# A change to a kernel

A Trainium2 kernel in raw Bass. Each change is traced through the code before it is run; then its result is given, and at the end why.

## The inputs

From the reference program:

~~~python
D_MODEL = 1024
BATCH = 1
SEQ = 256
DEPTH = 4
DEC_BATCH = 8
DEC_SEQ = 8
PAST_LEN = 2048
PAGE_SIZE = 128
N_MIXERS = 3
N_SGU_LAYERS = (DEPTH + 2) // 3
N_RET_LAYERS = (DEPTH + 1) // 3
N_GLA_LAYERS = DEPTH // 3
SGU_CHUNK = 128
SGU_WIDTH = D_MODEL
SGU_GROUPS = 4
RET_HEADS = 4
RET_DK = D_MODEL // RET_HEADS
RET_DV = 2 * D_MODEL // RET_HEADS
RET_CHUNK = 128
ROPE_BASE = 10000.0
GLA_HEADS = 4
GLA_DK = D_MODEL // 2 // GLA_HEADS
GLA_DV = D_MODEL // GLA_HEADS
GLA_GATE_RANK = 16
GLA_TAU = 16.0
GLA_CHUNK = 64
PEER_HEADS = 8
PEER_NKEYS = 128
PEER_EXPERTS = PEER_NKEYS * PEER_NKEYS
PEER_QDIM = 256
PEER_TOPK = 16
PEER_BLOCK = 256
DN_ALPHA = (2.0 * DEPTH) ** 0.25
DN_BETA = (8.0 * DEPTH) ** -0.25
LN_EPS = 1e-5
kernel_name = 'hybrid_sgu_retnet_gla_peer_step'
F32 = jnp.float32
~~~

The reference program's inputs, by name, type and shape:

~~~text
x_prompt: float32 [1, 256, 1024]
x_sample: float32 [8, 8, 1024]
state_ret: float32 [1, 8, 4, 256, 512]
state_gla: float32 [1, 8, 4, 128, 256]
sgu_w_in: float32 [2, 1024, 2048]
sgu_b_in: float32 [2, 2048]
sgu_v_g: float32 [2, 1024]
sgu_v_b: float32 [2, 1024]
sgu_w_s: float32 [2, 4, 128, 128]
sgu_b_s: float32 [2, 4, 128]
sgu_w_out: float32 [2, 1024, 1024]
ret_w_in: float32 [1, 1024, 6144]
ret_gn_g: float32 [1, 2048]
ret_w_out: float32 [1, 2048, 1024]
gla_w_in: float32 [1, 1024, 3088]
gla_w_a2: float32 [1, 16, 512]
gla_b_a: float32 [1, 512]
gla_rms_g: float32 [1, 256]
gla_w_out: float32 [1, 1024, 1024]
peer_w_q: float32 [4, 1024, 2048]
peer_keys_a: float32 [4, 128, 128]
peer_keys_b: float32 [4, 128, 128]
peer_u: float32 [4, 16384, 1024]
peer_v: float32 [4, 16384, 1024]
ln_g: float32 [4, 2, 1024]
ln_b: float32 [4, 2, 1024]
~~~

## The kernel

This version passes the check below. Parts that the changes do not touch are left out, as marked.

~~~python
from collections import namedtuple
import math
from contextlib import ExitStack, contextmanager
import numpy as np
import concourse.bass as bass
from concourse import mybir
F32 = mybir.dt.float32
F16 = mybir.dt.float16
U32 = mybir.dt.uint32
ALU = mybir.AluOpType
ACT = mybir.ActivationFunctionType
AX = mybir.AxisListType.X
D = 1024
KT = D // 128
PROMPT, NB, LS = 256, 8, 8
SAMPLE = NB * LS
T = PROMPT + SAMPLE
ROWS = [128, 128, SAMPLE]
TILES = [(0, 128), (128, 128), (256, SAMPLE)]
DEPTH = 4
PAST = 2048
H = 4
EPS = 1e-5
ALPHA = (2.0 * DEPTH) ** 0.25
# ... lines 25 to 39 stand in the diff
Job = namedtuple("Job", "col kind dest func bias scale width")
Side = namedtuple("Side", "signals load mask biases scalar vector tensor store")
Norm = namedtuple("Norm", "centre scaled squares deviation high sums offset")
# ... lines 43 to 45 left out
def shape_constants():
# ... lines 47 to 68 left out
    for i, (t0, n) in enumerate(TILES):
# ... lines 70 to 78 left out
    rows = np.ones((128, 1), f)
    return {
# ... lines 81 to 89 left out
        "c_levels": np.ascontiguousarray(np.stack(levels).astype(f).transpose(1, 0, 2)),
        "c_start": (rows * start[None]).astype(f),
        "c_dec": (rows[:, None] * dec[None]).astype(f),
# ... lines 93 to 98 stand in the diff
    def phase(*names):
        handles = [nc.alloc_semaphore(f"{n}_{nc.next_id()}") for n in names]
        with nc.Block() as block:
# ... lines 102 to 104 left out
    def linker(eng, sem):
        n = [0]
        def link(ins):
            n[0] += 1
            ins.then_inc(sem, 1)
            eng.wait_ge(sem, n[0])
        return link
    root = ExitStack()
    def sb(name, shape, dt=F32, ctx=root):
        return ctx.enter_context(nc.sbuf_tensor(f"{name}_{nc.next_id()}", shape, dt))
    ps = root.enter_context(nc.psum_tensor("ps", [128, 8, 512], F32))
    x_T = sb("x_T", [128, KT, T])
# ... lines 117 to 119 left out
    ident = sb("ident", [128, 128])
    mean_w = sb("mean_w", [128, 128])
    ln_T = sb("ln_T", [128, 2, DEPTH, 2, KT])
    ones = sb("ones", [1, 128])
    w_ones = sb("w_ones", [1, 128])
    eps = sb("eps", [128, 1])
# ... lines 126 to 131 stand in the diff
        pieces = [(i, t0, r, q) for i, (t0, r) in enumerate(TILES) for q in range(KT // 4)]
        def turned(n, r):
            return ps[:, n % 2, :].rearrange("p (j t) -> p j t", j=4)[:, :, 0:r]
        @block.sync
        def _(sp):
            sp.dma_start(ident[:], io["c_ident"]).then_inc(s.loaded, 16)
            sp.dma_start(x_tok[:, 0:2, :], io["x_prompt"].rearrange("b (i p) d -> p (b i) d", p=128)
                         ).then_inc(s.loaded, 16)
            sp.dma_start(x_tok[0:SAMPLE, 2, :], io["x_sample"].rearrange("b l d -> (b l) d")
                         ).then_inc(s.loaded, 16)
            sp.dma_start(ones[:], io["c_ones"]).then_inc(s.ln, 16)
# ... lines 143 to 146 left out
        def _(dve):
# ... lines 148 to 152 left out
            for n, (i, t0, r, q) in enumerate(pieces):
                dve.wait_ge(s.hi, n + 1)
                at = (slice(None), slice(4 * q, 4 * q + 4), slice(t0, t0 + r))
                nc.vector.tensor_tensor(x_lo[at], turned(n, r), x_hi[at], ALU.subtract).then_inc(s.tp_used, 1)
        @block.tensor
        def _(pe):
            pe.wait_ge(s.loaded, 48)
            for n, (i, t0, r, q) in enumerate(pieces):
                if n >= 2:
                    pe.wait_ge(s.tp_used, n - 1)
# ... lines 163 to 168 left out
            nc.tensor.transpose(ps[:, 2, 0:128], ln_rows[:], ident[:]).then_inc(s.tp, 1)
        @block.scalar
        def _(act):
            for n, (i, t0, r, q) in enumerate(pieces):
                at = (slice(None), slice(4 * q, 4 * q + 4), slice(t0, t0 + r))
                act.wait_ge(s.tp, n + 1)
                nc.scalar.copy(x_T[at], turned(n, r))
                nc.scalar.copy(x_hi[at], turned(n, r)).then_inc(s.hi, 1)
            act.wait_ge(s.tp, len(pieces) + 1)
            nc.scalar.copy(ln_T[:].rearrange("p m l w k -> p (m l w k)"), ps[:, 2, 0:128])
    def norm(layer, which, y_scale, sq, sd):
        def gain(k):
# ... lines 181 to 183 left out
        def centre(dve, s):
            for e in range(2):
# ... lines 186 to 190 left out
                nc.vector.scalar_tensor_tensor(out=x_T[:, f, PROMPT:T], in0=x_T[:, f, PROMPT:T],
                                               scalar=ALPHA * y_scale,
                                               in1=ps[:, 4, 256 * e:256 * e + 256].rearrange("p (b t) -> p b t", b=4),
                                               op0=ALU.mult, op1=ALU.add).then_inc(s.n_sum, 1)
            dve.wait_ge(s.n_mean, 1)
            for m in range(KT // 2):
                two = x_T[:, 2 * m:2 * m + 2, :]
                mean = ps[:, 5, 0:T].rearrange("p (o t) -> p o t", o=1).to_broadcast([128, 2, T])
                nc.vector.tensor_tensor(two, two, mean, ALU.subtract).then_inc(s.n_cen, 1)
# ... lines 200 to 221 left out
        def high(act, s, dst=x_hi):
            for k in range(KT):
                act.wait_ge(s.n_w, k + 1)
                nc.scalar.activation(dst[:, k, :], x_T[:, k, :], ACT.Identity, bias=shift(k)).then_inc(s.n_hi, 1)
# ... lines 226 to 236 left out
        def offset(pool, s):
            pool.wait_ge(s.n_lo, KT)
            nc.gpsimd.tensor_tensor(x_T[:], x_T[:], ln_T[:, 1, layer, which, :].rearrange("p (k o) -> p k o", o=1)
                                    .to_broadcast([128, KT, T]), ALU.add).then_inc(s.n_x, 1)
# ... lines 241 to 243 left out
    def project_in(w, jobs, layer, side=None, spaced=False):
# ... lines 245 to 252 left out
        with ExitStack() as ctx, phase(*arrivals, "w_hi", "w_lo", "lo_pool", "scaled", "pad", "out", "out_used",
                                       *NORM_SIGNALS, *(side.signals if side else ())) as (block, s):
            nm = None
            if layer:
                sq = sb("sq", [128, KT, T], ctx=ctx)
                sd = sb("sd", [128, T], ctx=ctx)
                nm = norm_of_experts(layer - 1, sq, sd)
# ... lines 260 to 263 left out
            w_hi = sb("w_hi", [128, 2, KT, GROUP], F16, ctx=ctx)
            w_lo = sb("w_lo", [128, 2, KT, GROUP], F16, ctx=ctx)
# ... lines 266 to 289 left out
            def _(pool):
                if nm:
                    for m in range(2, PARTS):
                        at = (slice(None), 0, tiles_of(m), slice(0, jobs[0].width))
# ... lines 294 to 416 left out
    def job(col, kind, dest, func=None, bias=None, scale=1.0, width=GROUP):
# ... lines 418 to 423 left out
            w_hi = sb("w_hi", [128, 4, D], F16, ctx=ctx)
            w_lo = sb("w_lo", [128, 4, D], F16, ctx=ctx)
# ... lines 426 to 584 left out
    def recurrent(kd, width, chunks, att, qc, qm, kp, km, dec, v, gate_T, gain, centre, s_in, state_in, state_out_p,
# ... lines 586 to 596 left out
        at = {u: n for n, u in enumerate(units)}
        et = width // 128
        with ExitStack() as ctx, phase(*(f"in{m}" for m in range(S0)), *(f"o{m}" for m in range(S1)), "first", "p_out", "kv",
# ... lines 600 to 714 left out
            def _(dve):
# ... lines 716 to 740 left out
                def moments(h):
# ... lines 742 to 750 left out
                    else:
                        link(nc.vector.tensor_tensor(ms[:, h, :], mv[:, h, :, 0], mv[:, h, :, 0], ALU.mult))
                        ins = nc.vector.tensor_tensor(ms[:, h, :], ms[:, h, :], mv[:, h, :, 1], ALU.add)
                    ins.then_inc(s.var, 1)
                def factors(h):
                    dve.wait_ge(s.std, h + 1)
                    ins = nc.vector.reciprocal(rs[:, h, :], sd[:, h, :])
                    if centre:
                        link(ins)
                        ins = nc.vector.scalar_tensor_tensor(out=off[:, h, :], in0=mv[:, h, :, 0], scalar=-1.0,
# ... lines 761 to 891 left out
                gain = sb("gain", [128, 16], ctx=ctx)
# ... lines 893 to 978 left out
    def gla(j, layer):
        with ExitStack() as cg:
# ... lines 981 to 983 left out
            with ExitStack() as ctx:
# ... lines 985 to 992 left out
                gain = sb("gain", [128, 8], ctx=ctx)
                with ExitStack() as cq:
# ... lines 995 to 1005 left out
                    with phase("loaded", "step", "z", "z_sb", "az", "ez", "l1", "cum", "dif", "mag", "ex", "lev", "sc",
# ... lines 1007 to 1036 left out
                        def _(pe):
# ... lines 1038 to 1042 left out
                            for n, (lv, i) in enumerate(units):
                                t0, r = TILES[i]
# ... lines 1045 to 1065 left out
                        def _(act):
# ... lines 1067 to 1076 left out
                            for lv in range(1, LEVELS):
# ... lines 1078 to 1083 left out
                                nc.scalar.activation(ex[:, p], dif[:, p], ACT.Exp, scale=-1.0 / 16).then_inc(s.ex, 1)
# ... lines 1085 to 1087 left out
                            nc.scalar.activation(ex[:, p], dif[:, p], ACT.Exp, scale=-1.0 / 16).then_inc(s.ex, 1)
                            act.wait_ge(s.ex, LEVELS - 1)
                            nc.scalar.activation(dif[:, 1 - p], cum[:], ACT.Exp, scale=1.0 / 16).then_inc(s.ex, 1)
# ... lines 1091 to 1102 left out
                        def _(dve):
                            link = linker(dve, s.step)
# ... lines 1105 to 1116 left out
                            def spread(lv):
                                size = 2 ** lv
                                a = cum[:].rearrange("p h (n c) -> p (h n) c", c=size)
                                o = dif[:, lv % 2].rearrange("p h (n c) -> p (h n) c", c=size)
                                mid = a[:, :, size // 2 - 1:size // 2].to_broadcast([128, H * T // size, size])
                                nc.vector.tensor_tensor(o, a, mid, ALU.subtract).then_inc(s.dif, 1)
                            def spread_last():
# ... lines 1124 to 1129 left out
                                for h in range(H):
                                    a = cum[:, h, PROMPT:T].rearrange("p (n c) -> p n c", c=LS)
                                    ins = nc.vector.tensor_tensor(o[:, h, PROMPT:T].rearrange("p (n c) -> p n c", c=LS),
# ... lines 1133 to 1135 left out
                            def gather(lv):
                                for n, (l2, i) in enumerate(units):
                                    if l2 != lv:
                                        continue
                                    t0, r = TILES[i]
# ... lines 1141 to 1189 left out
                recurrent(1, 256, [(0, 0, 64), (0, 64, 128), (1, 0, 64), (1, 64, 128)], att, qc,
                          qm[:].rearrange("p h k g j r -> p h k g (j r)"), kp, km, dec, v, g_T, gain, False, s_in,
                          io["state_gla"][j], out[4][j], out[5][j], io["gla_w_out"][j], w_slots)
            project_out(io["gla_w_out"][j], g_T, 8, layer, w_slots)
# ... lines 1194 to 1252 stand in the diff
                if len(shape) == 1:
                    return flat
                return flat.rearrange(f"p ({' '.join(names)}) -> p {' '.join(names)}",
                                      **dict(zip(names[1:], shape[1:])))
            def words(*shape):
                n = math.prod(shape)
                taken[0] += n
                return folded(behind[:, taken[0] - n:taken[0]], shape)
# ... lines 1261 to 1267 left out
            cand = words(2, PK, PK)
            cand2 = words(2, PK, PK)
            hot_ij = halves(4, PK, PK)
            pick = words(9, PH, PK)
            keys = words(2, NK)
            keys_no = words(NK)
# ... lines 1274 to 1276 left out
            best = words(2, PK)
            ci = words(2, PK).bitcast(U32)
            ij = words(4, PK).bitcast(U32)
# ... lines 1280 to 1286 stand in the diff
            def heads_of(i):
                return slice(0, per_row(i) * PH // 2)
            def lo_ready(eng, n):
                if by_pool(n):
                    eng.wait_ge(s.lo_pool, pool_count[n] + 1)
                else:
# ... lines 1293 to 1310 stand in the diff
                    if kind == "q":
                        src = query_block(layer, c)
                    elif kind == "u":
                        src = io["peer_uT"][layer * NK + c]
                    else:
                        src = io["peer_v"][layer * NK + c].rearrange("e (k d) -> e k d", d=128)
                    sp.dma_start(raw[:, n % RING], src).then_inc(raw_sem[n % RING], 16)
# ... lines 1318 to 1324 stand in the diff
            def _(act):
                def high(n):
                    p = n % RING
                    if n >= RING:
                        act.wait_ge(raw_sem[p], 16 * (n // RING))
                    if by_pool(n):
                        nc.scalar.activation(raw[:, p], raw[:, p], ACT.Copy, scale=scale_of(n)).then_inc(s.scaled, 1)
                        act.wait_ge(s.scaled, pool_count[n] + 1)
                    if n >= RING:
                        act.wait_ge(s.blk, n - RING + 1)
                    if by_pool(n):
                        nc.scalar.copy(b_hi[:, p], raw[:, p]).then_inc(s.hi, 1)
# ... lines 1337 to 1362 stand in the diff
                        act.wait_ge(s.sc, m + 1)
                        n = 2 * per_row(i)
                        nc.scalar.copy(sc[:, m, 0:n],
                                       ps[:, score_bank(m), 0:NK * n].rearrange("p (e n) -> p e n", e=n)
                                       ).then_inc(s.sc_sb, 1)
                def exponentials():
                    for i in range(3):
                        gate = pick[:, 3 * i + 2, heads_of(i)]
                        act.wait_ge(s.shift, 3 * (PH // 2 - 1) + i + 1)
# ... lines 1372 to 1383 stand in the diff
                nm.squares(act, s)
                high(2)
                nm.deviation(act, s)
                nm.high(act, s)
                for n in range(total):
                    kind = order[n][0]
                    if kind == "q":
                        query(n)
                    if n == first_u + EXP_AT:
# ... lines 1393 to 1407 stand in the diff
                        p = n % RING
                        pool.wait_ge(s.hi, n + 1)
                        nc.gpsimd.tensor_tensor(b_lo[:, p], raw[:, p], b_hi[:, p], ALU.subtract
                                                ).then_inc(s.lo_pool, 1)
            @block.tensor
            def _(pe):
                def feature_block(n, bank):
                    p = n % RING
                    dst = ps[:, bank, 0:T]
                    pe.wait_ge(s.hi, n + 1)
                    for k in range(KT):
                        if n == 0:
                            pe.wait_ge(s.n_lo, k + 1)
                        nc.tensor.matmul(dst, b_hi[:, p, k, :], x_hi[:, k, :], start=(k == 0), stop=False)
                        nc.tensor.matmul(dst, b_hi[:, p, k, :], x_lo[:, k, :], start=False, stop=False)
                    lo_ready(pe, n)
                    for k in range(KT):
                        last = nc.tensor.matmul(dst, b_lo[:, p, k, :], x_hi[:, k, :], start=False,
# ... lines 1426 to 1450 stand in the diff
                        if m >= 6:
                            pe.wait_ge(s.sc_sb, m - 5)
                        for e in range(4):
                            row, col = (0, NK * e) if i < 2 else (SAMPLE * (e // 2), NK * (e % 2))
                            last = nc.tensor.matmul(ps[row:row + r, score_bank(m), col:col + NK],
                                                    q_T[:, 4 * g + e, t0:t0 + r], keys[:, e % 2, :], start=True,
# ... lines 1457 to 1486 stand in the diff
                    kind, c = order[n]
                    if kind == "q":
                        if n >= 2:
# ... lines 1490 to 1509 stand in the diff
                def low(n):
                    p = n % RING
                    dve.wait_ge(s.hi, n + 1)
                    nc.vector.scalar_tensor_tensor(out=b_lo[:, p].rearrange("p k e -> p (k e)"),
# ... lines 1514 to 1523 stand in the diff
                        last = nc.vector.max(out=v_of(jj)[:, 0:8], in_=src(jj))
                    link(last)
                    for jj in range(n):
# ... lines 1527 to 1538 left out
                def choose(g, i):
# ... lines 1540 to 1560 left out
                    ids = idf[:, 0:2 * nh].rearrange("p (h n) k -> p h n k", n=2)
                    for n in range(2):
                        rows = [128, nh * PK, PK]
# ... lines 1564 to 1573 left out
                    for n in range(2):
                        nc.vector.tensor_reduce(pick[:, 3 * i + n, heads], hot_ij[:, 2 * n:2 * n + nh], AX, ALU.add)
# ... lines 1576 to 1610 stand in the diff
                    for i in range(3):
# ... lines 1612 to 1631 stand in the diff
            yield_layers[layer % 3](layer // 3, layer)
            peer(layer)
        with ExitStack() as ctx, phase(*NORM_SIGNALS, "tp", "out0", "out1", "stored") as (block, s):
# ... lines 1635 to 1637 left out
            nm = norm_of_experts(DEPTH - 1, sq, sd)
# ... lines 1639 to 1649 left out
            def _(act):
# ... lines 1651 to 1653 left out
                for i in range(3):
                    act.wait_ge(s.tp, 1 + i)
                    nc.scalar.copy(*half_of(i, 0)).then_inc(s.out0, 1)
# ... lines 1657 to 1667 left out
            def _(sp):
                for i in range(3):
                    sp.wait_ge(s.out0, i + 1)
                    sp.wait_ge(s.out1, i + 1)
                    dst = out[0][0, 128 * i:128 * i + 128, :] if i < 2 else out[1].rearrange("b l d -> (b l) d")
                    sp.dma_start(dst, y_tok[0:ROWS[i], i, :]).then_inc(s.stored, 16)
# ... lines 1674 to 1678 left out
def kernel(**inputs):
# ... lines 1680 to 1695 left out
    io = {n[3:]: nc.dram_tensor(n, v.shape, mybir.dt.from_np(v.dtype), kind="ExternalInput").ap()
# ... lines 1697 to 1701 left out
~~~

## The check

Each version is built for the chip and then run in the instruction-level simulator with its race detector on. The run must end, and the outputs must be finite and agree with the reference within bounds. A version can fail by a data race, a semaphore race, a deadlock, NaN or inf, wrong values, a read of memory that it has not written, or a refusal by the build. The simulator fills memory that was never written with NaN and refuses most reads of bytes that still belong to an earlier tile.

## Change 1, to the kernel above

~~~diff
--- before.py
+++ after.py
@@ -25,15 +25,17 @@
 GROUP = 512
 LEVELS = 7
 PH, PK, NK = 8, 16, 128
-HALF = NK // 2
 RING = 3
-REUSE = 4
 ORDER = (2, 0, 1)
 GT = 8
-GROUPS = T // GT
-CHOOSE_AT = 72
+GROUPS = PROMPT // GT
+CHOOSE_AT = 67
 POOL_TO = 72
 EXP_AT, TURN_AT, LISTS_AT = 50, 51, 53
+GATES_AT = 56
+PICKS = PH * PK * SAMPLE // 128
+CHUNK = 16
+BUFS = 6
 U_SCALE, V_SCALE, G_SCALE = 64.0, 16.0, 16.0
 W_SCALE = 64.0
 LOWEST = -3.0e38
@@ -93,6 +95,8 @@
         "c_ident": np.eye(128, dtype=f),
         "c_iota": (rows * np.arange(NK)[None]).astype(f),
         "c_ones": np.ones((1, 128), f),
+        "c_tok": (np.arange(128) % SAMPLE).astype(f)[:, None],
+        "c_pair": (V_SCALE * (np.arange(128)[:, None] % SAMPLE == np.arange(SAMPLE)[None, :])).astype(f),
     }
 def build(nc, io, out):
     @contextmanager
@@ -126,6 +130,7 @@
     warm = sb("warm", [128, 1])
     y_eps = sb("y_eps", [128, 2])
     x_spill = nc.dram_tensor("x_spill", [128, KT, T], F32, kind="Internal").ap()
+    h_dram = nc.dram_tensor("h_dram", [128, NK, SAMPLE], F32, kind="Internal").ap()
     with ExitStack() as start_ctx, phase("loaded", "ln", "tp", "tp_used", "hi") as (block, s):
         x_tok = sb("x_tok", [128, 3, D], ctx=start_ctx)
         ln_rows = sb("ln_rows", [128, 128], ctx=start_ctx)
@@ -1194,59 +1199,72 @@
     def query_block(layer, n):
         return io["peer_w_q"][layer][:, NK * n:NK * n + NK].rearrange("(k p) n -> p k n", p=128)
     def peer(layer):
-        order = [("q", n) for n in range(2 * PH)]
-        order += [("u", c) for c in range(HALF)] + [("u", c) for c in range(HALF + REUSE, NK)]
-        for k in range(REUSE):
-            order += [("v", HALF - REUSE + k), ("u", HALF + k)]
-        order += [("v", c) for c in range(HALF - REUSE)] + [("v", c) for c in range(HALF, NK)]
+        order = [("q", n) for n in range(2 * PH)] + [("u", c) for c in range(NK)] + [("v", c) for c in range(NK)]
         total = len(order)
-        first_u, last_u = 2 * PH, order.index(("u", HALF + REUSE - 1))
-        u_order = [c for kind, c in order if kind == "u"]
-        v_order = [c for kind, c in order if kind == "v"]
-        def slot(c):
-            return c if c < HALF else c - REUSE
+        first_u, first_v = 2 * PH, 2 * PH + NK
         def by_pool(n):
-            return n < POOL_TO
+            if n < POOL_TO:
+                return True
+            return (n - POOL_TO) % 2 == 0 if n < first_v else (n - first_v) % 4 == 3
         pool_count = [sum(by_pool(m) for m in range(n)) for n in range(total + 1)]
-        start_1, start_2 = first_u + HALF, last_u + 1
-        after = {}
-        for j in range(GROUPS):
-            after.setdefault(start_1 + j * 56 // GROUPS, []).append(j)
-            after.setdefault(start_2 + j * 56 // GROUPS, []).append(GROUPS + j)
-        G_BANKS = ((7, 0, 1), (7, 5, 6))
-        SCORE_BANKS = (0, 1, 2, 3, 4, 7)
-        H_BANK = 5
+        after = {first_u + GATES_AT + 2 * j: j for j in range(GROUPS)}
+        made = [GATES_AT + 2 * j + 1 for j in range(GROUPS)]
+        first_gated = made[0]
+        G_BANKS = (0, 2, 6)
+        SCORE_BANKS = (0, 1, 2, 3, 6, 7)
+        H_BANK = 4
         score_after = {4 * g + 5: g for g in range(PH // 2)}
-        slots = NK - REUSE
+        elem_at = {first_v + 5 + q: q for q in range(PICKS)}
+        add_at = {first_v + 16 + q * 27 // 16: q for q in range(PICKS)}
+        row_at = {n + 1: q + BUFS for n, q in add_at.items() if q + BUFS < PICKS}
+        def gated(c):
+            return GT * sum(m <= c for m in made)
         def score_bank(m):
             return SCORE_BANKS[m % 6]
-        def group_bank(j):
-            return G_BANKS[j // GROUPS][j % 3]
+        def group(j):
+            return ps[:, G_BANKS[j % 3]:G_BANKS[j % 3] + 2, :].rearrange("p b (t a) -> p (b t) a", a=NK)
         with ExitStack() as ctx, phase("raw0", "raw1", "raw2", "scaled", "hi", "lo_pool", "lo_vec", "blk", "q_used",
                                        "gelu", "loaded", "sc", "sc_sb", "step", "shift", "exp", "ready", "tp", "tp_used",
                                        "gates", "low", "eq", "hot", "grp", "mult", "w_hi", "w_lo", "spill",
+                                       "rest", "gated", "ids", "acc", "gain", "h_out0", "h_out1",
+                                       *(f"el{m}" for m in range(PICKS // 8)), *(f"row{m}" for m in range(BUFS)),
                                        *NORM_SIGNALS) as (block, s):
-            acts = sb("acts", [128, slots, T], ctx=ctx)
+            acts = sb("acts", [128, NK, PROMPT], ctx=ctx)
             b_hi = sb("b_hi", [128, RING, KT, 128], F16, ctx=ctx)
             b_lo = sb("b_lo", [128, RING, KT, 128], F16, ctx=ctx)
-            w_hi = sb("w_hi", [128, RING, T], F16, ctx=ctx)
-            w_lo = sb("w_lo", [128, RING, T], F16, ctx=ctx)
+            w_hi = sb("w_hi", [128, RING, PROMPT], F16, ctx=ctx)
+            w_lo = sb("w_lo", [128, RING, PROMPT], F16, ctx=ctx)
             iota = sb("iota", [128, NK, 2], F16, ctx=ctx)
-            lists_T = sb("lists_T", [128, 3, T], F16, ctx=ctx)
+            lists_T = sb("lists_T", [128, 3, PROMPT], F16, ctx=ctx)
+            fresh = sb("fresh", [128, RING, PROMPT], ctx=ctx)
+            stage = sb("stage", [128, 2, CHUNK, SAMPLE], ctx=ctx)
+            own = sb("own", [128, 2, D], ctx=ctx)
+            acc = sb("acc", [128, D], ctx=ctx)
+            ids_row = sb("ids_row", [128, PICKS], U32, ctx=ctx)
+            ids_el = sb("ids_el", [128, PICKS], U32, ctx=ctx)
+            gate_s = sb("gate_s", [128, PICKS], ctx=ctx)
+            h_s = sb("h_s", [128, PICKS], ctx=ctx)
+            pair = sb("pair", [128, SAMPLE], ctx=ctx)
+            tok = sb("tok", [128, 1], ctx=ctx)
             raw_sem = (s.raw0, s.raw1, s.raw2)
-            nm = norm(layer, 0, W_SCALE, acts[:, HALF:HALF + KT, :], acts[:, HALF - 1, :])
-            spare = x_T[:].rearrange("p k t -> p (k t)").bitcast(F16)
-            used = [0]
-            def half_words(n):
-                used[0] += n
-                return spare[:, used[0] - n:used[0]]
-            ea_T = half_words(T)
+            h_out = (s.h_out0, s.h_out1)
+            el_sem = (s.el0, s.el1, s.el2, s.el3, s.el4, s.el5, s.el6, s.el7)
+            row_sem = (s.row0, s.row1, s.row2, s.row3, s.row4, s.row5)
+            flat = acts[:].rearrange("p a t -> p (a t)")
+            nm = norm(layer, 0, W_SCALE, flat[:, 0:KT * T].rearrange("p (k t) -> p k t", k=KT),
+                      flat[:, KT * T:(KT + 1) * T])
+            x_flat = x_T[:].rearrange("p k t -> p (k t)")
+            spare, own_half = x_flat.bitcast(F16), own[:].rearrange("p b d -> p (b d)").bitcast(F16)
+            ea_T = spare[:, 0:PROMPT]
             eb_T, gh_T, gl_T = (lists_T[:, m, :] for m in range(3))
-            hot_b = half_words(2 * GT * NK).rearrange("p (g t k e) -> p g t k e", g=2, t=GT // 2, e=2)
-            hot = half_words(GT * HALF).rearrange("p (t k e) -> p t k e", t=GT // 2, e=2)
-            hot_hi = half_words(2 * GT * HALF).rearrange("p (g t k e) -> p g t k e", g=2, t=GT // 2, e=2)
-            hot_lo = half_words(2 * GT * HALF).rearrange("p (g t k e) -> p g t k e", g=2, t=GT // 2, e=2)
-            behind = acts[:, CHOOSE_AT:slots, :].rearrange("p a t -> p (a t)")
+            def one_hots(flat_half, n):
+                return flat_half.rearrange("p (g t k e) -> p g t k e", g=n, t=GT // 2, e=2)
+            hot_b = one_hots(spare[:, PROMPT:PROMPT + 2 * GT * NK], 2)
+            hot = one_hots(spare[:, PROMPT + 2 * GT * NK:PROMPT + 3 * GT * NK], 1)[:, 0]
+            hot_hi, hot_lo = (one_hots(own_half[:, 2 * GT * NK * m:2 * GT * NK * (m + 1)], 2) for m in range(2))
+            rows = [own[:, 0, :], own[:, 1, :], x_flat[:, 0:D], x_flat[:, D:2 * D]]
+            rows += [stage[:, m].rearrange("p c t -> p (c t)") for m in range(2)]
+            behind = acts[:, CHOOSE_AT:NK, :].rearrange("p a t -> p (a t)")
             taken = [0]
             def folded(flat, shape):
                 names = "abc"[:len(shape)]
@@ -1280,7 +1298,7 @@
             ijf = halves(4, PK)
             tot = words(3, PH)
             inv = words(3, PH)
-            gt_T = words(T)
+            gt_T = words(PROMPT)
             dsts = (ea_T, eb_T, gt_T)
             def per_row(i):
                 return 2 if i < 2 else 1
@@ -1293,18 +1311,18 @@
                     eng.wait_ge(s.lo_vec, n - pool_count[n] + 1)
             def scale_of(n):
                 return V_SCALE if order[n][0] == "v" else U_SCALE
-            def spread(x, width, t):
-                return x[:, t].rearrange("p (t o e) -> p t o e", o=1, e=2).to_broadcast([128, GT // 2, width, 2])
-            def numbers(k0, width):
-                return iota[:, k0:k0 + width].rearrange("p (o k) e -> p o k e", o=1).to_broadcast(
-                    [128, GT // 2, width, 2])
+            def spread(x, t):
+                return x[:, t].rearrange("p (t o e) -> p t o e", o=1, e=2).to_broadcast([128, GT // 2, NK, 2])
+            def numbers():
+                return iota[:].rearrange("p (o k) e -> p o k e", o=1).to_broadcast([128, GT // 2, NK, 2])
             def tokens(j):
-                return slice(GT * (j % GROUPS), GT * (j % GROUPS) + GT)
+                return slice(GT * j, GT * j + GT)
             @block.sync
             def _(sp):
                 for m, name in enumerate(("peer_keys_aT", "peer_keys_bT")):
                     sp.dma_start(keys[:, m, :], io[name][layer]).then_inc(s.loaded, 16)
-                sp.dma_start(keys_no, io["c_iota"]).then_inc(s.loaded, 16)
+                for dst, name in ((keys_no, "c_iota"), (tok[:], "c_tok"), (pair[:], "c_pair")):
+                    sp.dma_start(dst, io[name]).then_inc(s.loaded, 16)
                 for n in range(RING, total):
                     kind, c = order[n]
                     lo_ready(sp, n - RING)
@@ -1318,7 +1336,8 @@
                     if n == 2 * PH:
                         sp.wait_ge(s.n_x, 1)
                         sp.dma_start(x_spill, x_T[:]).then_inc(s.spill, 16)
-                sp.wait_ge(s.mult, 2 * GROUPS)
+                sp.wait_ge(s.mult, GROUPS)
+                sp.wait_ge(s.acc, PICKS)
                 sp.dma_start(x_T[:], x_spill).then_inc(s.spill, 16)
                 sp.wait_ge(s.spill, 32)
             @block.scalar
@@ -1337,26 +1356,43 @@
                     else:
                         nc.scalar.activation(b_hi[:, p], raw[:, p], ACT.Copy, scale=scale_of(n)).then_inc(s.hi, 1)
                     if order[n][0] == "v":
-                        gated_high(v_order.index(order[n][1]))
-                def gated_high(k):
-                    c = v_order[k]
-                    act.wait_ge(s.mult, GROUPS if c < HALF else 2 * GROUPS)
-                    nc.scalar.copy(w_hi[:, k % RING], acts[:, slot(c), :]).then_inc(s.w_hi, 1)
+                        gated_high(order[n][1])
+                def gated_high(c):
+                    act.wait_ge(s.mult, GROUPS)
+                    if c >= first_gated:
+                        act.wait_ge(s.gated, c - first_gated + 1)
+                    nc.scalar.copy(w_hi[:, c % RING], acts[:, c, :]).then_inc(s.w_hi, 1)
                 def query(n):
                     act.wait_ge(s.blk, n + 1)
                     nc.scalar.activation(q_T[:, n, :], ps[:, H_BANK + n % 2, 0:T], ACT.Copy,
                                          scale=1.0 / U_SCALE).then_inc(s.q_used, 1)
                 def gelu(n):
                     c = order[n][1]
-                    k = u_order.index(c)
+                    bank, part = H_BANK + c % 2, gated(c)
                     act.wait_ge(s.blk, n + 1)
-                    if slot(c) >= CHOOSE_AT:
+                    if c >= CHOOSE_AT:
                         act.wait_ge(s.low, 1)
-                    if c in range(HALF, HALF + REUSE):
-                        act.wait_ge(s.w_hi, c - HALF + 1)
-                        act.wait_ge(s.w_lo, c - HALF + 1)
-                    nc.scalar.activation(acts[:, slot(c), :], ps[:, H_BANK + k % 2, 0:T], ACT.Gelu_apprx_tanh,
+                    if c >= first_gated + RING:
+                        act.wait_ge(s.gated, c - RING - first_gated + 1)
+                    if part:
+                        nc.scalar.activation(fresh[:, c % RING, 0:part], ps[:, bank, 0:part], ACT.Gelu_apprx_tanh,
+                                             scale=1.0 / U_SCALE)
+                    if part < PROMPT:
+                        nc.scalar.activation(acts[:, c, part:PROMPT], ps[:, bank, part:PROMPT], ACT.Gelu_apprx_tanh,
+                                             scale=1.0 / U_SCALE)
+                    m = c // CHUNK
+                    if m >= 2:
+                        act.wait_ge(h_out[m % 2], 16 * (m // 2))
+                    nc.scalar.activation(stage[:, m % 2, c % CHUNK, :], ps[:, bank, PROMPT:T], ACT.Gelu_apprx_tanh,
                                          scale=1.0 / U_SCALE).then_inc(s.gelu, 1)
+                def store_h(m):
+                    act.wait_ge(s.gelu, CHUNK * (m + 1))
+                    nc.scalar.dma_start(h_dram[:, CHUNK * m:CHUNK * m + CHUNK, :], stage[:, m % 2]
+                                        ).then_inc(h_out[m % 2], 16)
+                def rest(j):
+                    act.wait_ge(s.grp, j + 1)
+                    nc.scalar.copy(acts[:, made[j]:NK, tokens(j)],
+                                   group(j)[:, :, made[j]:NK].rearrange("p t a -> p a t")).then_inc(s.rest, 1)
                 def scores(g):
                     for i in range(3):
                         m = 3 * g + i
@@ -1372,12 +1408,12 @@
                         nc.scalar.activation(gate, gate, ACT.Exp).then_inc(s.exp, 1)
                 def lists():
                     act.wait_ge(s.spill, 16)
-                    for i, (t0, r) in enumerate(TILES):
+                    for i, (t0, r) in enumerate(TILES[:2]):
                         act.wait_ge(s.tp, i + 1)
                         for m in range(3):
                             nc.scalar.copy(dsts[m][:, t0:t0 + r], ps[:, i, 128 * m:128 * m + r]
                                            ).then_inc(s.tp_used, 1)
-                    act.wait_ge(s.tp_used, 9)
+                    act.wait_ge(s.tp_used, 6)
                     nc.scalar.copy(gh_T, gt_T).then_inc(s.gates, 1)
                 high(0)
                 high(1)
@@ -1393,15 +1429,46 @@
                         exponentials()
                     if n == first_u + LISTS_AT:
                         lists()
+                    if n - 1 in after:
+                        rest(after[n - 1])
                     if kind == "u":
                         gelu(n)
+                    if first_u < n <= first_v and (n - first_u) % CHUNK == 0:
+                        store_h((n - first_u) // CHUNK - 1)
                     if n in score_after:
                         scores(score_after[n])
                     if n + RING < total:
                         high(n + RING)
             @block.gpsimd
             def _(pool):
+                values = io["peer_v"].rearrange("c e d -> (c e) d")
+                h_flat = h_dram.rearrange("e c (t o) -> (e c t) o", o=1)
+                def row(q):
+                    pool.wait_ge(s.ids, 1)
+                    nc.gpsimd.indirect_dma_start(
+                        out=rows[q % BUFS], out_offset=None, in_=values,
+                        in_offset=bass.IndirectOffsetOnAxis(ap=ids_row[:, q:q + 1], axis=0)
+                    ).then_inc(row_sem[q % BUFS], 16)
+                def element(q):
+                    nc.gpsimd.indirect_dma_start(
+                        out=h_s[:, q:q + 1], out_offset=None, in_=h_flat,
+                        in_offset=bass.IndirectOffsetOnAxis(ap=ids_el[:, q:q + 1], axis=0)
+                    ).then_inc(el_sem[q // 8], 16)
                 for n in range(total):
+                    if n == first_v - 2:
+                        pool.wait_ge(s.grp, GROUPS)
+                        for q in range(4):
+                            row(q)
+                    if n == first_v + 5:
+                        pool.wait_ge(s.h_out0, 16 * (NK // CHUNK // 2))
+                        pool.wait_ge(s.h_out1, 16 * (NK // CHUNK // 2))
+                        for q in range(4, BUFS):
+                            row(q)
+                    if n in elem_at:
+                        element(elem_at[n])
+                    if n in row_at:
+                        pool.wait_ge(s.acc, row_at[n] - BUFS + 1)
+                        row(row_at[n])
                     if n == RING:
                         nm.offset(pool, s)
                     if by_pool(n):
@@ -1426,25 +1493,26 @@
                                                 stop=(k == KT - 1))
                     last.then_inc(s.blk, 1)
                 def v_block(n):
-                    p, k = n % RING, v_order.index(order[n][1])
-                    begin, end = k == 0, k == NK - 1
+                    p, c = n % RING, order[n][1]
+                    begin, end = c == 0, c == NK - 1
                     pe.wait_ge(s.hi, n + 1)
                     lo_ready(pe, n)
-                    pe.wait_ge(s.w_hi, k + 1)
-                    pe.wait_ge(s.w_lo, k + 1)
+                    pe.wait_ge(s.w_hi, c + 1)
+                    pe.wait_ge(s.w_lo, c + 1)
                     for f in range(KT):
                         for m, (vv, ww) in enumerate(((b_hi, w_hi), (b_hi, w_lo), (b_lo, w_hi))):
-                            lhs, g = vv[:, p, f, :], k % RING
-                            nc.tensor.matmul(ps[:, f // 2, 256 * (f % 2):256 * (f % 2) + 256], lhs, ww[:, g, 0:PROMPT],
-                                             start=(begin and m == 0 and f % 2 == 0), stop=(end and m == 2),
-                                             skip_group_check=True)
-                            last = nc.tensor.matmul(ps[:, 4, SAMPLE * f:SAMPLE * f + SAMPLE], lhs, ww[:, g, PROMPT:T],
-                                                    start=(begin and m == 0 and f == 0), stop=(end and m == 2),
-                                                    skip_group_check=True)
+                            last = nc.tensor.matmul(ps[:, f // 2, 256 * (f % 2):256 * (f % 2) + 256], vv[:, p, f, :],
+                                                    ww[:, c % RING, :], start=(begin and m == 0 and f % 2 == 0),
+                                                    stop=(end and m == 2), skip_group_check=True)
                     last.then_inc(s.blk, 1)
+                def sample_rows():
+                    pe.wait_ge(s.acc, PICKS)
+                    for f in range(KT):
+                        nc.tensor.matmul(ps[:, 4, SAMPLE * f:SAMPLE * f + SAMPLE], acc[:, 128 * f:128 * f + 128],
+                                         pair[:], start=True, stop=True)
                 def scores(g):
                     if g == 0:
-                        pe.wait_ge(s.loaded, 48)
+                        pe.wait_ge(s.loaded, 80)
                     pe.wait_ge(s.q_used, 4 * g + 4)
                     for i, (t0, r) in enumerate(TILES):
                         m = 3 * g + i
@@ -1457,30 +1525,22 @@
                                                     stop=True)
                         last.then_inc(s.sc, 1)
                 def turn():
-                    for i, (t0, r) in enumerate(TILES):
+                    for i, (t0, r) in enumerate(TILES[:2]):
                         pe.wait_ge(s.ready, i + 1)
                         for m in range(3):
                             src = pick[:, 3 * i + m, heads_of(i)].rearrange("p h k -> p (h k)")
-                            if i < 2:
-                                last = nc.tensor.transpose(ps[:, i, 128 * m:128 * m + r], src, ident[:])
-                                continue
-                            for o in (0, SAMPLE):
-                                at = slice(o, o + SAMPLE)
-                                last = nc.tensor.matmul(ps[at, i, 128 * m:128 * m + SAMPLE], src[at], ident[at, at],
-                                                        start=True, stop=True)
+                            last = nc.tensor.transpose(ps[:, i, 128 * m:128 * m + r], src, ident[:])
                         last.then_inc(s.tp, 1)
                 def scatter(j):
-                    p, h = j % 2, j // GROUPS
+                    p = j % 2
                     pe.wait_ge(s.hot, j + 1)
                     if j >= 3:
                         pe.wait_ge(s.mult, j - 2)
-                    if j == GROUPS:
-                        pe.wait_ge(s.gelu, NK)
+                        pe.wait_ge(s.rest, j - 2)
                     for e in range(GT):
-                        dst = ps[:, group_bank(j), HALF * e:HALF * e + HALF]
-                        rows = hot_b[:, p, e // 2, :, e % 2]
-                        nc.tensor.matmul(dst, rows, hot_hi[:, p, e // 2, :, e % 2], start=True, stop=False)
-                        last = nc.tensor.matmul(dst, rows, hot_lo[:, p, e // 2, :, e % 2], start=False, stop=True)
+                        dst, row = group(j)[:, e, :], hot_b[:, p, e // 2, :, e % 2]
+                        nc.tensor.matmul(dst, row, hot_hi[:, p, e // 2, :, e % 2], start=True, stop=False)
+                        last = nc.tensor.matmul(dst, row, hot_lo[:, p, e // 2, :, e % 2], start=False, stop=True)
                     last.then_inc(s.grp, 1)
                 nm.sums(pe, s)
                 for n in range(total):
@@ -1490,20 +1550,20 @@
                             pe.wait_ge(s.q_used, n - 1)
                         feature_block(n, H_BANK + n % 2)
                     elif kind == "u":
-                        k = u_order.index(c)
-                        if k < 2:
-                            pe.wait_ge(s.q_used, 2 * PH - 1 + k)
+                        if c < 2:
+                            pe.wait_ge(s.q_used, 2 * PH - 1 + c)
                         else:
-                            pe.wait_ge(s.gelu, k - 1)
-                        feature_block(n, H_BANK + k % 2)
+                            pe.wait_ge(s.gelu, c - 1)
+                        feature_block(n, H_BANK + c % 2)
                     else:
                         v_block(n)
                     if n in score_after:
                         scores(score_after[n])
                     if n == first_u + TURN_AT:
                         turn()
-                    for j in after.get(n, ()):
-                        scatter(j)
+                    if n in after:
+                        scatter(after[n])
+                sample_rows()
             @block.vector
             def _(dve):
                 link = linker(dve, s.step)
@@ -1514,10 +1574,9 @@
                                                    in0=raw[:, p].rearrange("p k e -> p (k e)"), scalar=scale_of(n),
                                                    in1=b_hi[:, p].rearrange("p k e -> p (k e)"), op0=ALU.mult,
                                                    op1=ALU.subtract).then_inc(s.lo_vec, 1)
-                def gated_low(k):
-                    c = v_order[k]
-                    dve.wait_ge(s.w_hi, k + 1)
-                    nc.vector.tensor_tensor(w_lo[:, k % RING], acts[:, slot(c), :], w_hi[:, k % RING], ALU.subtract
+                def gated_low(c):
+                    dve.wait_ge(s.w_hi, c + 1)
+                    nc.vector.tensor_tensor(w_lo[:, c % RING], acts[:, c, :], w_hi[:, c % RING], ALU.subtract
                                             ).then_inc(s.w_lo, 1)
                 def top16(n, src, scratch, v_of, i_of):
                     for jj in range(n):
@@ -1576,35 +1635,61 @@
                 def finish(i):
                     at = heads_of(i)
                     gate = pick[:, 3 * i + 2, at]
+                    dst = gate if i < 2 else gate_s[:].rearrange("p (h k) -> p h k", k=PK)
                     dve.wait_ge(s.exp, i + 1)
                     link(nc.vector.tensor_reduce(tot[:, i, at], gate, AX, ALU.add))
                     link(nc.vector.reciprocal(inv[:, i, at], tot[:, i, at]))
-                    nc.vector.scalar_tensor_tensor(out=gate, in0=gate, scalar=G_SCALE,
+                    nc.vector.scalar_tensor_tensor(out=dst, in0=gate, scalar=G_SCALE,
                                                    in1=inv[:, i, at].rearrange("p (h o) -> p h o", o=1)
                                                    .to_broadcast([128, at.stop, PK]), op0=ALU.mult, op1=ALU.mult
                                                    ).then_inc(s.ready, 1)
+                def sample_ids():
+                    ia, ib = (pick[:, 6 + m, heads_of(2)].rearrange("p h k -> p (h k)") for m in range(2))
+                    at_row, at_el = (cand[:, m].rearrange("p a b -> p (a b)")[:, 0:PICKS] for m in range(2))
+                    nc.vector.scalar_tensor_tensor(out=at_row, in0=ia, scalar=float(NK), in1=ib, op0=ALU.mult,
+                                                   op1=ALU.add)
+                    link(nc.vector.scalar_tensor_tensor(out=at_el, in0=ib, scalar=float(NK), in1=ia, op0=ALU.mult,
+                                                        op1=ALU.add))
+                    nc.vector.tensor_scalar(at_row, at_row, float(layer * NK * NK), None, ALU.add)
+                    link(nc.vector.tensor_scalar(at_el, at_el, float(SAMPLE), tok[:], ALU.mult, ALU.add))
+                    nc.vector.tensor_copy(ids_row[:], at_row)
+                    nc.vector.tensor_copy(ids_el[:], at_el).then_inc(s.ids, 1)
                 def hots(j):
                     t, p = tokens(j), j % 2
                     if j:
                         dve.wait_ge(s.hot, j)
-                    nc.vector.tensor_tensor(hot[:], numbers(HALF * (j // GROUPS), HALF), spread(ea_T, HALF, t),
-                                            ALU.is_equal).then_inc(s.eq, 1)
-                    nc.vector.tensor_tensor(hot_b[:, p], numbers(0, NK), spread(eb_T, NK, t), ALU.is_equal)
+                    nc.vector.tensor_tensor(hot, numbers(), spread(ea_T, t), ALU.is_equal).then_inc(s.eq, 1)
+                    nc.vector.tensor_tensor(hot_b[:, p], numbers(), spread(eb_T, t), ALU.is_equal)
                     dve.wait_ge(s.eq, j + 1)
-                    nc.vector.tensor_tensor(hot_hi[:, p], hot[:], spread(gh_T, HALF, t), ALU.mult)
-                    nc.vector.tensor_tensor(hot_lo[:, p], hot[:], spread(gl_T, HALF, t), ALU.mult
-                                            ).then_inc(s.hot, 1)
+                    nc.vector.tensor_tensor(hot_hi[:, p], hot, spread(gh_T, t), ALU.mult)
+                    nc.vector.tensor_tensor(hot_lo[:, p], hot, spread(gl_T, t), ALU.mult).then_inc(s.hot, 1)
                 def multiply(j):
-                    half, lo = j // GROUPS, (j // GROUPS) * (HALF - REUSE)
-                    if j % GROUPS == 0:
-                        dve.wait_ge(s.gelu, NK if half else HALF)
-                    dve.wait_ge(s.grp, j + 1)
-                    at = acts[:, lo:lo + HALF, tokens(j)] if not half else acts[:, HALF - REUSE:slots, tokens(j)]
-                    nc.vector.tensor_tensor(at, at, ps[:, group_bank(j), :].rearrange("p (t a) -> p a t", a=HALF),
-                                            ALU.mult).then_inc(s.mult, 1)
+                    dve.wait_ge(s.gelu, made[j])
+                    dve.wait_ge(s.rest, j + 1)
+                    at = acts[:, 0:made[j], tokens(j)]
+                    nc.vector.tensor_tensor(at, at, group(j)[:, :, 0:made[j]].rearrange("p t a -> p a t"), ALU.mult
+                                            ).then_inc(s.mult, 1)
+                def gate_fresh(c):
+                    dve.wait_ge(s.gelu, c + 1)
+                    at = acts[:, c, 0:gated(c)]
+                    nc.vector.tensor_tensor(at, at, fresh[:, c % RING, 0:gated(c)], ALU.mult).then_inc(s.gated, 1)
+                def add_row(q):
+                    if q % 8 == 0:
+                        dve.wait_ge(el_sem[q // 8], 128)
+                        nc.vector.tensor_tensor(h_s[:, q:q + 8], h_s[:, q:q + 8], gate_s[:, q:q + 8], ALU.mult
+                                                ).then_inc(s.gain, 1)
+                        dve.wait_ge(s.gain, q // 8 + 1)
+                    dve.wait_ge(row_sem[q % BUFS], 16 * (q // BUFS + 1))
+                    weight = h_s[:, q:q + 1]
+                    if q == 0:
+                        nc.vector.tensor_scalar(acc[:], rows[0], weight, None, ALU.mult).then_inc(s.acc, 1)
+                        return
+                    dve.wait_ge(s.acc, q)
+                    nc.vector.scalar_tensor_tensor(out=acc[:], in0=rows[q % BUFS], scalar=weight, in1=acc[:],
+                                                   op0=ALU.mult, op1=ALU.add).then_inc(s.acc, 1)
                 nm.centre(dve, s)
                 nm.scaled(dve, s)
-                dve.wait_ge(s.loaded, 48)
+                dve.wait_ge(s.loaded, 80)
                 link(nc.vector.tensor_copy(iota[:], keys_no.rearrange("p (k o) -> p k o", o=1)
                                            .to_broadcast([128, NK, 2])))
                 for g in range(PH // 2):
@@ -1612,20 +1697,25 @@
                         choose(g, i)
                 for i in range(3):
                     finish(i)
+                sample_ids()
                 dve.wait_ge(s.gates, 1)
                 nc.vector.tensor_tensor(gl_T, gt_T, gh_T, ALU.subtract).then_inc(s.low, 1)
                 dve.wait_ge(s.low, 1)
                 hots(0)
                 for n in range(total):
-                    for j in after.get(n - RING, ()):
-                        if j + 1 < 2 * GROUPS:
-                            hots(j + 1)
+                    done = n - RING
+                    if after.get(done, GROUPS) + 1 < GROUPS:
+                        hots(after[done] + 1)
                     if n >= RING and not by_pool(n):
                         low(n)
-                    if n >= RING and order[n][0] == "v":
-                        gated_low(v_order.index(order[n][1]))
-                    for j in after.get(n - RING, ()):
-                        multiply(j)
+                    if order[n][0] == "v":
+                        gated_low(order[n][1])
+                    if done in after:
+                        multiply(after[done])
+                    if first_gated <= done - first_u < NK:
+                        gate_fresh(done - first_u)
+                    if n in add_at:
+                        add_row(add_at[n])
     with root:
         yield_layers = (sgu, retention, gla)
         for layer in range(DEPTH):
~~~

### Trace

1. Hunks in order.
   - Constants: `GROUPS = PROMPT // GT` = 32, `CHOOSE_AT = 67`, `PICKS` = 8·16·64/128 = 64, `CHUNK = 16`, `BUFS = 6`. New inputs `c_tok`, `c_pair`, and DRAM `h_dram`.
   - Peer set-up: plain q/u/v order, alternating `by_pool`, new bank lists, `H_BANK = 4`, and `acts` as [128,128,256]. New SBUF: `fresh`, `stage`, `own`, `acc`, ids, `gate_s`, `h_s`, `pair`, `tok`. Scratch is laid over `acts`, `x_T`, `own`.
   - Sync: `loaded` reaches 80; the reload of `x_T` waits for `mult` and `acc`.
   - ACT: split `gelu`, `store_h`, `rest`, `gated` waits. Pool: row and element gathers.
   - PE: 256-wide value blocks, two-bank scatter, `sample_rows`. DVE: `sample_ids`, `gate_fresh`, `add_row`, reshaped `multiply`.

2. Space. Old local tiles: acts 158720, b 12288, w 3840, iota 512, lists 1920: 177280 bytes per partition. New: 131072 + 12288 + 3072 + 512 + 1536 + fresh 3072 + stage 8192 + own 8192 + acc 4096 + four 256-byte tiles 1024 + pair 256 + tok 4 = 173316. The total falls, even with small padding.

3. Does the scratch still fit behind row 67? `behind` shrinks from 52·320 = 16640 to 61·256 = 15616 words. The printed users (`cand` 512, `cand2` 512, `hot_ij` 512, `pick` 1152, `keys` 256 and smaller ones) come to about 3.5K. The declarations at 1261 to 1267 and 1274 to 1276 are left out. If they hold `q_T` (16·320 = 5120) and `sc` (12·4·128 = 6144), about 800 words remain for the rest. This stays open but does not point to a failure.

4. The other overlays. `spare` uses 256 + 3·1024 = 3328 halves, 1664 of the 2560 words of `x_T`. `hot_hi` and `hot_lo` take 2048 halves each, filling the 4096 of `own`. Each stage half is 16·64 = 1024 words, one row. `lists` waits for `spill` 16 before writing `ea_T`, and DVE waits for `gates` before writing one-hots. Closed.

5. The norm scratch is now rows 0 to 11 of `acts`. The first gelu follows sixteen query blocks, and block 0 waits for every `n_lo`, which follows the norm's work. Bank 4 is first overwritten by block 0 after `pe.wait_ge(s.n_lo, k + 1)`; `centre` reads it before the mean. Closed.

6. Group timing. `after[16+56+2j] = j`, `made[j] = 57+2j`, last 119. For j=0, DVE calls `hots(0)` before its loop. For j=1 at n=74, `hots(1)` stands at DVE n=75, ahead of `low(75)`, and `low(74)` is already done, so PE can finish block 74 and scatter. For j=3 at n=78, scatter needs `mult` 1 and `rest` 1: `multiply(0)` is at DVE n=75. `rest(3)` comes at ACT n=79, after `high(81)` was issued at iteration 78. No cycle. For j=31 at n=134, `multiply(31)` is at n=137; ACT first needs `mult` 32 in `high(144)` at iteration 141.

7. Double buffer `hot_b[:, p]`: is scatter j-2 finished when `hots(j)` rewrites it? `multiply(j-2)` runs two DVE iterations earlier and waits for `rest` j-1, which waits for `grp` j-1. Closed.

8. Which cells of `acts` hold gelu and which hold gates? For c=57, `gated` = 8: `rest(0)` put gates into tokens 0..7 of rows 57..127, and gelu writes tokens 8..255 to `acts`, 0..7 to `fresh`. For c=100, 22 groups are made, 176 tokens are fresh. For c=119 all 256 are. `multiply(j)` covers only rows below `made[j]`, where tokens of j still hold gelu, and waits for exactly that gelu count. `gate_fresh(c)` runs at DVE 16+c+3, one iteration after the last multiply that waited for the relevant `rest`. Complementary, no gap or double product.

9. `fresh` ring: gelu(c) from c=60 waits for `gated` c-59, supplied at DVE iteration 16+c by `gate_fresh(c-3)`. The preceding `low(16+c)`, where DVE has one, needs only `hi`, issued three ACT iterations earlier. Closed. `rest(0)` also writes rows 67 upwards over old scratch: it needs `grp` 1, then `hot` 1, issued after `sample_ids` and after the read of `gt_T` closed by `dve.wait_ge(s.low, 1)`.

10. PSUM. Groups use banks 0-1, 2-3, 6-7; u blocks use 4 and 5. `group` flattens two adjacent 512-word banks to eight runs of 128, and each matmul writes within one bank. The Trainium skill calls two engines on one bank and quadrant a collision; ACT's `rest(j)` and DVE's `multiply(j)` share a group, but `dve.wait_ge(s.rest, j + 1)` separates them, and scatter waits for both before reuse. Value block 0 starts on banks 0..3 after `w_hi` 1, hence after `mult` 32. Transposes on banks 0 and 1 are read before `gates`, ahead of scatter 0.

11. Store of h. `stage` halves alternate; gelu(32) waits for `h_out0` 16, whose store was issued at ACT n=32, before that gelu at n=48. The last store is issued at n=144. Pool waits for 64 on both semaphores, four stores each, before gathering elements and before rows 4 and 5 reuse `stage`. Every `h_dram` cell is written.

12. Addresses. Group output partition is b and column is a, so h for a pick sits at (b·128+a)·64+t: `at_el` gives that with `tok` = p mod 64. The row is layer·16384 + a·128 + b. Values stay near a million or below, exact in fp32. `pick[:, 6 + m, heads_of(2)]` is 4·16 = 64 columns, matching `PICKS`. DVE waits for `loaded` 80 = five transfers, so `tok` is present. `at_row` is covered by the link on the later DVE instruction; `ids` rises on the last copy.

13. Gathers. Rows 0..3 are issued at Pool n=142 after `grp` 32, when PE has finished with `own` and `x_T` one-hots. Elements 0..7 go out at n=149..156; `add_row(0)` is at DVE n=160, `add_row(63)` at n=266 of 272. Could eight transfers on one `el` semaphore satisfy a wait early? The Trainium skill warns that partial counts prove nothing; the wait is for all 128. Row q+6 is issued at Pool one iteration after `add_row(q)` and waits for `acc` q+1, so one transfer is in flight per row semaphore. Pool's waits for `acc` point only to earlier DVE iterations.

14. `add_row`: the product into `h_s` is followed by a `gain` wait, and each accumulate waits for `acc` q. `gate_s` carries `G_SCALE`, `pair` carries `V_SCALE`, matching the prompt path. `sample_rows` waits for `acc` 64, whose chain includes all gelu reads of bank 4; each matmul starts and stops alone on disjoint columns, so cleared bits cost nothing. Layout f·64 matches what `centre` reads. `sp` reloads `x_T` only after both rows and one-hots are spent.

15. Names: `choose` assigns its own `rows` locally, so no clash with the new list. Whether the left-out part of `choose` calls `spread` cannot be seen.

16. Forecast: a pass. The riskiest access is the gather into rows overlaid on `x_T`, `own` and `stage`, closed by `pool.wait_ge(s.grp, GROUPS)` and the two `h_out` waits. The remaining doubt is the unseen scratch total and race-detector strictness about ACT and DVE order.

Verdict before the run: it passes the check (chance of passing: 77 in 100).

### Result

The version passed the check. It also gave the right result on a Trainium2 chip.

## Why change 1 passed

A near version failed with a data race:

~~~text
PsumBankConflict: PSUM bank conflict (core 0): DVE READ(ps) and the earlier Activation READ(ps) both use PSUM bank 0, partitions 0-31, and nothing orders them: the earlier instruction is Activation instruction #382 and engine DVE is only synchronized with Activation instructions through #381.
Prior Instruction I-2745 : ACT TensorCopy wait:S[grp_1464]>=1 out=[dt.float32@acts_1502_set+14592:[[32768, 128], [256, 71], [1, 8]]] in=[dt.float32@ps_set+57:[[4096, 128], [1, 71], [128, 8]]]  update:S[rest_1469]++1
[cut]
~~~

From that version to this one:

~~~diff
--- before.py
+++ after.py
@@ -1666,5 +1666,5 @@
                 def multiply(j):
                     dve.wait_ge(s.gelu, made[j])
-                    dve.wait_ge(s.grp, j + 1)
+                    dve.wait_ge(s.rest, j + 1)
                     at = acts[:, 0:made[j], tokens(j)]
                     nc.vector.tensor_tensor(at, at, group(j)[:, :, 0:made[j]].rearrange("p t a -> p a t"), ALU.mult
~~~

The tightest place is group j's pair of PSUM banks. After `scatter(j)` two engines read that pair: ACT in `rest(j)` (rows `made[j]` to 127) and DVE in `multiply(j)` (rows below `made[j]`). The column ranges are disjoint, but the Trainium skill's PSUM page states that two engines on one bank and quadrant collide, reads against reads included. `dve.wait_ge(s.rest, j + 1)` lets DVE start only once ACT's copy has completed. That copy itself waited for `grp`, so dropping the direct `grp` wait loses nothing.

The near version had `dve.wait_ge(s.grp, j + 1)`. Both readers then waited for the same scatter and not for each other. Its message names the pair: an ACT TensorCopy waiting for `grp` 1, reading `ps` from column 57 with 71 rows (128 − 57) and raising `rest`, which is `rest(0)`; and a DVE read of bank 0, likely `multiply(0)`, ordered with ACT only through #381, one short of #382. In the earlier passing kernel `multiply` also waited on its scatter only through `grp`, but `rest` did not exist and ACT did not read a group's scattered sums.

Reuse is covered too: `scatter(j)` waits for both `mult` and `rest` at `j - 2`.

The trace in hindsight. Step 10 decided it: it paired `rest(j)` with `multiply(j)` and closed the pair with the very line the near version lacks, though step 16 ranked the overlaid gather as riskier. Step 6 is false in "`low(74)` is already done": `by_pool(74)` is true, so Pool makes that `b_lo` and DVE has no such step. Step 8 is false in "one iteration after": c = 58 runs at n = 77 while `multiply(0)` is at 75, two apart. Neither affects the conclusion. Step 3 guessed the shapes of `q_T` and `sc` from left-out declarations, and step 15 left a use of `spread` open; the pass settles that the scratch builds and that nothing there fails.

To carry over. When a change adds a second engine that reads a PSUM bank and quadrant, check that one reader is ordered after the other's completion, as here by a wait for its completion semaphore; a shared wait on the producer does not order them, even on disjoint columns.
